# A change to a kernel

A Trainium2 kernel in Tile. Each change is traced through the code before it is run; then its result is given, and at the end why.

## The inputs

From the reference program:

~~~python
D_MODEL = 1024
BATCH = 1
SEQ = 256
DEPTH = 2
MIX_WIDTH = D_MODEL
ATTN_WIDTH = MIX_WIDTH // 2
HGRN_WIDTH = MIX_WIDTH - ATTN_WIDTH
HEAD_DIM = 64
N_ATTN_HEADS = ATTN_WIDTH // HEAD_DIM
HGRN_EXPAND = 64
N_HGRN_HEADS = HGRN_WIDTH // HGRN_EXPAND
HGRN_VDIM = HGRN_WIDTH // N_HGRN_HEADS
DILATED_PATTERNS = ((128, 1), (512, 4), (2048, 16))
ATTN_BLOCK = 128
HGRN_CHUNK = 64
ROPE_THETA = 10000.0
N_EXPERTS = 16
N_GROUPS = 4
EXPERTS_PER_GROUP = N_EXPERTS // N_GROUPS
TOP_K = 2
D_FF_EXPERT = 512
RMS_EPS = 1e-6
IN_COLS = 3 * ATTN_WIDTH + 4 * HGRN_WIDTH
kernel_name = 'hybrid_dilated_attn_hgrn2_grouped_moe_adaln'
_drawn_inputs = setup_inputs
def setup_inputs(seed: int = 0) -> dict:
    key = jax.random.key(seed)
    ks = jax.random.split(key, 16)
    D, E, F = D_MODEL, N_EXPERTS, D_FF_EXPERT
    offsets = jax.random.randint(ks[2], (BATCH, 1), 0, 1024, dtype=jnp.int32)
    positions = (offsets + jnp.arange(SEQ, dtype=jnp.int32)[None, :]).astype(jnp.int32)
    return {
        'x': jax.random.normal(ks[0], (BATCH, SEQ, D), jnp.float32),
        'c': jax.random.normal(ks[1], (BATCH, D), jnp.float32),
        'positions': positions,
        'w_in': jax.random.normal(ks[3], (DEPTH, D, IN_COLS), jnp.float32) * D ** -0.5,
        'w_out': jax.random.normal(ks[4], (DEPTH, MIX_WIDTH, D), jnp.float32) * MIX_WIDTH ** -0.5,
        'attn_norm': 1.0 + 0.05 * jax.random.normal(ks[5], (DEPTH, ATTN_WIDTH), jnp.float32),
        'hgrn_norm': 1.0 + 0.05 * jax.random.normal(ks[6], (DEPTH, HGRN_WIDTH), jnp.float32),
        'lb_params': 0.5 * jax.random.normal(ks[7], (DEPTH, HGRN_WIDTH), jnp.float32),
        'ada_w': jax.random.normal(ks[8], (DEPTH, D, 6 * D), jnp.float32) * (0.5 * D ** -0.5),
        'ada_b': 0.02 * jax.random.normal(ks[9], (DEPTH, 6 * D), jnp.float32),
        'w_router': jax.random.normal(ks[10], (D, E), jnp.float32) * D ** -0.5,
        'b_router': 0.01 * jax.random.normal(ks[11], (E,), jnp.float32),
        'w_gate': jax.random.normal(ks[12], (DEPTH, E, D, F), jnp.float32) * D ** -0.5,
        'w_up': jax.random.normal(ks[13], (DEPTH, E, D, F), jnp.float32) * D ** -0.5,
        'w_down': jax.random.normal(ks[14], (DEPTH, E, F, D), jnp.float32) * F ** -0.5,
        'final_norm': 1.0 + 0.05 * jax.random.normal(ks[15], (D,), jnp.float32),
    }
def setup_inputs(seed=0):
    import zlib
    import numpy as np
    out = dict(_drawn_inputs(seed))
    spreads = {}
    factors = {'hgrn_norm': 2.862, 'lb_params': 4.71}
    for name, (base, spread) in spreads.items():
        noise = np.random.default_rng([zlib.crc32(name.encode()), seed]).standard_normal(out[name].shape)
        drawn = base * np.exp(spread * noise) if base else spread * noise
        out[name] = __import__('jax').numpy.asarray(drawn.astype(out[name].dtype))
    for name, factor in factors.items():
        out[name] = (out[name] * factor).astype(out[name].dtype)
    return out
~~~

## The kernel

This version passes the check below. Parts that the changes do not touch are left out, as marked.

~~~python
from contextlib import ExitStack
import concourse.bass as bass
import concourse.tile as tile
from concourse import mybir
from concourse._compat import with_exitstack
F32 = mybir.dt.float32
I32 = mybir.dt.int32
F32R = mybir.dt.float32r
AF = mybir.ActivationFunctionType
ALU = mybir.AluOpType
AX = mybir.AxisListType
P = 128
D = 1024
S = 256
L = 2
NE = 16
FF = 512
EPS = 1e-6
BIG = 1000.0
SHARES = ((96, 32), (96, 32), (96, 32), (64, 64), (64, 64), (64, 64), (64, 64))
MIX_SLOTS = 8
MOE_EXTRA = 7
HOLD_FROM = 7
SPLIT_BUFS = 4
TWO_PI = 6.283185307179586
C_ID = 0
C_ONE = 128
C_INVF = 256
C_EARLY = 288
C_BIAS = 288
C_U = 672
C_IOTA = 800
C_LM = 1056
C_LO = 1504
C_UP = 1520
C_KEY = 1536
C_NUM = 1552
C_CAP = 1568
C_POW = 1584
C_N = 1600
class Ring:
    def __init__(self, tc, pool, nslots):
        self.nc = tc.nc
        self.free = []
        self.extra = set()
        self.bound = 0
        self.gate = 0
        self.hold = False
        self.specs = []
        self.issued = []
        self.n_issued = 0
        self.count = 0
        self.add(pool, nslots)
    def add(self, pool, n, extra=False):
        for _ in range(n):
            key = (pool, f"w{self.count}")
            self.count += 1
            self.free.append(key)
            if extra:
                self.extra.add(key)
    def pump(self):
        while self.n_issued < len(self.specs) and not self.hold:
            keys = [k for k in self.free if self.n_issued < self.bound or k not in self.extra]
            if not keys or self.n_issued >= self.gate:
                break
            key = keys[0]
            self.free.remove(key)
            pool, tag = key
            label, width, src = self.specs[self.n_issued]
            t = pool.tile([P, 2048], F32, tag=tag, name=f"{tag}_{self.n_issued}")
            v = t.rearrange("p (a b) -> p a b", b=width)
            self.nc.sync.dma_start(v, src() if callable(src) else src)
            self.issued.append((key, label, v))
            self.n_issued += 1
    def drop_extra(self):
        assert all(k in self.free for k in self.extra)
        self.free = [k for k in self.free if k not in self.extra]
        self.extra = set()
    def take(self, label):
        for i, (key, lab, v) in enumerate(self.issued):
            if lab == label:
                del self.issued[i]
                return key, v
        raise KeyError(label)
    def release(self, key):
        self.free.append(key)
        self.pump()
HF, HQ, AQ, AK, AV, HI, HG = 4, 3, 0, 1, 2, 5, 6
@with_exitstack
def tile_trunk(ctx: ExitStack, tc: tile.TileContext, x, c, positions, w_in, w_out, attn_norm,
# ... lines 91 to 93 left out
    pe, ve, ac, gp = nc.tensor, nc.vector, nc.scalar, nc.gpsimd
    cp = ctx.enter_context(tc.tile_pool(name="cp", bufs=1))
    mp = ctx.enter_context(tc.tile_pool(name="mp", bufs=1))
    wp = ctx.enter_context(tc.tile_pool(name="wp", bufs=1))
    pp = ctx.enter_context(tc.tile_pool(name="pp", bufs=2, space=bass.MemoryType.PSUM))
    ps_n = [0]
    def psum(tag):
        ps_n[0] += 1
        return pp.tile([P, 512], F32, tag=tag, name=f"{tag}_{ps_n[0]}")
    ring = Ring(tc, wp, MIX_SLOTS)
    lp = ctx.enter_context(tc.tile_pool(name="lp", bufs=1))
    def spec8(label, src):
        v = src.rearrange("(p j) f -> p j f", j=8)
        return [(label + (h,), 512, v[:, 4 * h:4 * h + 4, :]) for h in range(2)]
    def spec4(label, src, perm):
        v = src.rearrange(perm, p=P)
        return [(label + (h,), 1024, v[:, 2 * h:2 * h + 2, :]) for h in range(2)]
    def add_ada(l, b):
        ring.specs += spec8(("ada", l, b), ada_w[l, :, b * 512:(b + 1) * 512])
    ORDER = (HF, HQ, AQ, AK, AV, HI, HG)
    ADA_AFTER = {HF: ((1, 4),), HQ: (), AQ: ((1, 5),), AK: ((1, 6),), AV: ((1, 7),), HI: ((1, 8),), HG: ((1, 9),)}
    COL_AFTER = {HF: (), HQ: (), AQ: (0,), AK: (1,), AV: (2,), HI: (3,), HG: ()}
    expert = {}
    def expert_spec(nm, w, l, g, i, h):
        def src():
            if g == 0:
                v = w[l, i]
            else:
                v = w[l, bass.ds(expert[l](g, i), 1)].rearrange("o a b -> (o a) b")
            if nm == "d":
                return v.rearrange("(p j) d -> p j d", j=4)[:, 2 * h:2 * h + 2, :]
            return v.rearrange("(p j) f -> p j f", j=8)[:, 4 * h:4 * h + 4, :]
        return ((nm, l, g, i, h), 1024 if nm == "d" else 512, src)
# ... lines 127 to 150 left out
    cs = cp.tile([P, C_N], F32, name="cs")
    X = cp.tile([P, 2, D], F32, name="X")
    cT = cp.tile([P, 8], F32, name="cT")
    brow = cp.tile([P, 512], F32, name="brow")
    posi = cp.tile([P, 2], I32, name="posi")
    wr = cp.tile([P, 8, NE], F32, name="wr")
    br = cp.tile([P, NE], F32, name="br")
    prow = cp.tile([32, P], F32, name="prow")
    pcol = cp.tile([P, 24], F32, name="pcol")
# ... lines 160 to 174 left out
    ring.pump()
    sy.dma_start(cs[:, C_EARLY:C_N], cst[:, C_EARLY:C_N])
    sy.dma_start(wr, w_router.rearrange("(p j) e -> p j e", j=8))
    with nc.allow_non_contiguous_dma(reason="small parameter columns"):
        sy.dma_start(br, b_router[None, :].to_broadcast([P, NE]))
    ring.gate = gates[0]
    lbp = pcol[:, 0:8].rearrange("p (l g) -> p l g", l=L)
    gains = pcol[:, 8:24].rearrange("p (k l g) -> p k l g", k=2, l=L)
    ident = cs[:, C_ID:C_ID + 128]
    abias = cs[:, C_BIAS:C_BIAS + 384]
    umat = cs[:, C_U:C_U + 128]
    ones = cs[:, C_ONE:C_ONE + 128]
    iota = cs[:, C_IOTA:C_IOTA + 256]
    invf = cs[:, C_INVF:C_INVF + 32]
    lm = cs[:, C_LM:C_LM + 448].bitcast(I32).rearrange("p (l t) -> p l t", l=7)
    lo4 = cs[:, C_LO:C_LO + 16].rearrange("p (i j) -> p i j", j=4)
    up4 = cs[:, C_UP:C_UP + 16].rearrange("p (i j) -> p i j", j=4)
    keyc = cs[:, C_KEY:C_KEY + 16]
    num = cs[:, C_NUM:C_NUM + 16]
    caps = cs[:, C_CAP:C_CAP + 16]
    pow2 = cs[:, C_POW:C_POW + 16]
    mhalf = cp.tile([P, 4], F32, name="mhalf")
    gp.memset(mhalf, -0.5)
    cact = cp.tile([P, 8], F32, name="cact")
    cz = cp.tile([P, 8, 32], F32, name="cz")
    gp.memset(cz, 0.0)
    ac.activation(cact, cT, AF.Sigmoid)
    ve.tensor_tensor(cact, cact, cT, op=ALU.mult)
    ve.tensor_copy(cz[:, :, 0], cact)
    lb = cp.tile([P, L, 4], F32, name="lb")
    oml = cp.tile([P, L, 4], F32, name="oml")
    def lower_bounds():
        pst = psum("mm")
        pe.transpose(pst[:, 0:24], prow[0:24, :], ident[0:24, 0:24])
        ve.tensor_copy(pcol, pst[:, 0:24])
        tmp4 = cp.tile([P, 4], F32, name="tmp4")
        mx4 = cp.tile([P, 4], F32, name="mx4")
# ... lines 212 to 223 left out
    cosf = cp.tile([P, 2, 64], F32, name="cosf")
    sinf = cp.tile([P, 2, 64], F32, name="sinf")
    def rope_tables():
        posf = cp.tile([P, 2], F32, name="posf")
        ang = cp.tile([P, 2, 32], F32, name="ang")
        kk = cp.tile([P, 2, 32], F32, name="kk")
        ve.tensor_copy(posf, posi)
        for tt in range(2):
            ve.tensor_scalar(ang[:, tt, :], invf, posf[:, tt:tt + 1], None, op0=ALU.mult)
        magic = 12582912.0
        ve.tensor_scalar(kk, ang, 1.0 / TWO_PI, magic, op0=ALU.mult, op1=ALU.add)
        ve.tensor_scalar(kk, kk, magic, None, op0=ALU.subtract)
        for cc in (6.28125, 0.0019350051879882812, 3.019916050561733e-07):
            ve.scalar_tensor_tensor(ang, kk, -cc, ang, op0=ALU.mult, op1=ALU.add)
# ... lines 238 to 240 left out
        ac.activation(kk, ang, AF.Sin, scale=0.5)
        ve.tensor_tensor(kk, kk, kk, op=ALU.mult)
        ve.tensor_scalar(cosf[:, :, 0:32], kk, -2.0, 1.0, op0=ALU.mult, op1=ALU.add)
        ve.tensor_copy(cosf[:, :, 32:64], cosf[:, :, 0:32])
        ve.tensor_scalar(sinf[:, :, 0:32], sinf[:, :, 32:64], -1.0, None, op0=ALU.mult)
    mcol = cp.tile([P, 2, 8], F32, name="mcol")
    modB = {}
    ssum = cp.tile([P, 4], F32, name="ssum")
    rstd = cp.tile([P, 4], F32, name="rstd")
    def rsqrt_of(dst, src, n):
        gp.tensor_scalar(dst, src, 1.0 / n, EPS, op0=ALU.mult, op1=ALU.add)
        gp.tensor_tensor(dst, dst, mhalf[:, :dst.shape[1]], op=ALU.pow)
    def ada_rows(l, b, tag):
        ps = psum(tag)
        for r in range(2):
            key, w = ring.take(("ada", l, b, r))
            for t in range(4):
                pe.matmul(ps[32 * t:32 * t + 32, :], cz[:, r * 4 + t, :], w[:, t, :], start=(r == 0), stop=(r == 1),
                          tile_position=(0, 32 * t))
            ring.release(key)
        acc = mp.tile([P, 512], F32, tag="acc", name=f"acc{l}_{b}")
        k = l * 12 + b
        ve.scalar_tensor_tensor(acc, brow, ident[:, k:k + 1], ps, op0=ALU.mult, op1=ALU.add)
        return acc
    def ada_init(l, b, tag, eng):
        acc = mp.tile([P, 512], F32, tag=tag, name=f"{tag}{l}_{b}")
        k = l * 12 + b
        eng.tensor_scalar(acc, brow, ident[:, k:k + 1], None, op0=ALU.mult)
        return acc
    def ada_rows_ve(l, b):
        acc = ada_init(l, b, "accn", ve)
        for r in range(2):
            key, w = ring.take(("ada", l, b, r))
            for t in range(4):
                j = r * 4 + t
                ve.scalar_tensor_tensor(acc, w[:, t, :], cact[:, j:j + 1], acc, op0=ALU.mult, op1=ALU.add)
                if t == 3:
                    ring.release(key)
                yield
        ada_col(b, acc, "at")
        yield
    def ada_rows_ap(l, b, out):
        acc = ada_init(l, b, "acc", gp)
        for r in range(2):
            key, w = ring.take(("ada", l, b, r))
            for t in range(4):
                j = r * 4 + t
                ac.activation(w[:, t, :], w[:, t, :], AF.Copy, scale=cact[:, j:j + 1])
                gp.tensor_tensor(acc, acc, w[:, t, :], op=ALU.add)
                if t == 3:
                    ring.release(key)
                yield
        out.append(acc)
    def ada_col(b, acc, tag):
        pst = psum(tag)
        w, half = b // 2, b % 2
        av = acc.rearrange("k (m e) -> k m e", e=8)
        hs = slice(64 * half, 64 * half + 64)
        for j in range(8):
            pe.matmul(pst[hs, j:j + 1], av[:, :, j], ones[:, 0:1], start=True, stop=True,
                      tile_position=(0, 64 * half))
        ve.tensor_scalar(mcol[hs, w, :], pst[hs, 0:8], float(w), None, op0=ALU.add)
    def ada_cols(l):
        prev = None
        for b in range(4):
            acc = ada_rows(l, b, "at")
            if prev is not None:
                ada_col(*prev, "mm")
            prev = (b, acc)
        ada_col(*prev, "mm")
    def ada_block(l, b, pool, on_pe):
        w, half = b // 2 - 2, b % 2
        if half == 0:
            modB[w] = pool.tile([P, D], F32, tag=f"mod{w % 3}", name=f"mod{w}_{l}")
        if on_pe:
            acc = ada_rows(l, b, "at")
            yield
        else:
            box = []
            yield from ada_rows_ap(l, b, box)
            acc = box[0]
        ps = psum("at")
        pe.matmul(ps, ones, acc, start=True, stop=True)
        dst = modB[w][:, half * 512:(half + 1) * 512]
        if w == 2:
            ve.tensor_scalar(dst, ps, 1.0, None, op0=ALU.add)
        else:
            ac.activation(dst, ps, AF.Copy)
        yield
    def rms_stat(junk, tt):
        ac.activation(junk, X[:, tt, :], AF.Square, accum_out=ssum[:, tt:tt + 1])
        rsqrt_of(rstd[:, tt:tt + 1], ssum[:, tt:tt + 1], D)
    def rms_hat(dst, tt):
        rms_stat(dst[:, tt, :], tt)
        ac.activation(dst[:, tt, :], X[:, tt, :], AF.Copy, scale=rstd[:, tt:tt + 1])
    halves = ((0, 64, 0), (64, 128, 1))
    def mixing(l, sp, carry):
        xh = mp.tile([P, 2, D], F32, tag="h", name=f"xh{l}")
        pss = [psum(t) for t in ("tr", "tr", "hg", "hg")]
        for tt in range(2):
            rms_hat(xh, tt)
            for j in range(8):
                o = (j % 2) * 256 + tt * 128
                pe.transpose(pss[j // 2][:, o:o + 128], xh[:, tt, j::8], ident)
        if l == 0:
            rope_tables()
            lower_bounds()
            ada_cols(0)
        F = sp.tile([P, 4, S], F32, tag="F", name="F")
        K = sp.tile([P, 4, S], F32, tag="K", name="K")
        Q = sp.tile([P, 4, 2, S], F32, tag="Q", name="Q")
        VG = mp.tile([P, 2048], F32, tag="h", name=f"VG{l}")
        Vh = VG[:, 0:1024].rearrange("p (t e) -> p t e", t=2)
        G = VG[:, 1024:2048].rearrange("p (g t) -> p g t", g=4)
        V = sp.tile([P, 2, 512], F32, tag="V", name="V")
        QT = sp.tile([P, 4, 2, S], F32, tag="QT", name="QT")
        KT = sp.tile([P, 4, S], F32, tag="KT", name="KT")
        ST0 = sp.tile([P, 8, S], F32, tag="ST0", name="ST0")
        ST1 = sp.tile([P, 8, P], F32, tag="ST1", name="ST1")
# ... lines 360 to 364 left out
        pieces = [(("in", l, b, h), j, 0, j == 3) for b in ORDER for h in range(2) for j in range(4)]
        pieces += [(("out", l, 0, h), j, c0, j == 1 and c0 == 512) for h in range(2) for j in range(2) for c0 in (0, 512)]
        pieces += [(("out", l, 1, h), j, c0, j == 1 and c0 == 512) for c0 in (0, 512) for h in range(2) for j in range(2)]
        held = {}
        n_split = [0]
        def split_next():
# ... lines 371 to 377 left out
            key, wt = held[lab]
            src = wt[:, j, c0:c0 + 512]
            hi = lp.tile([P, 512], F32R, tag="whi", bufs=SPLIT_BUFS, name="whi")
            lo = lp.tile([P, 512], F32R, tag="wlo", bufs=SPLIT_BUFS, name="wlo")
            ac.activation(hi, src, AF.Copy)
            (gp if i % 3 == 2 else ve).tensor_tensor(lo, src, hi.bitcast(F32), op=ALU.subtract)
            splits.append((hi, lo))
            if last:
                ring.release(key)
        def next_split(ahead=True):
            if not splits:
                split_next()
            r = splits.pop(0)
            if ahead:
                split_next()
            return r
        for _ in range(SPLIT_BUFS - 1):
            split_next()
        hH = lp.tile([P, 8, S], F32R, tag="hH", name="hH")
        hL = lp.tile([P, 8, S], F32R, tag="hL", name="hL")
        for j in range(8):
            ps = pss[j // 2][:, (j % 2) * 256:(j % 2) * 256 + 256]
            if j % 2 == 0:
                t32 = lp.tile([P, 2, S], F32, tag="rt1", bufs=2, name="t32")
# ... lines 402 to 406 left out
        def mm3(ps, aH, aL, bH, bL, first, last):
            pe.matmul(ps, aH, bH, start=first, stop=False)
            pe.matmul(ps, aH, bL, start=False, stop=False)
            pe.matmul(ps, aL, bH, start=False, stop=last)
        def chan_major():
            pss = [psum("mm"), psum("mm")]
            for j in range(8):
                hi, lo = next_split()
                for cg in range(4):
                    cc = slice(cg * 128, (cg + 1) * 128)
                    o = pss[cg // 2][:, (cg % 2) * 256:(cg % 2) * 256 + 256]
                    mm3(o, hi[:, cc], lo[:, cc], hH[:, j, :], hL[:, j, :], j == 0 and cg % 2 == 0, j == 7 and cg % 2 == 1)
                if j < 7:
                    yield None
            yield [ps.rearrange("p (i t) -> p i t", i=2) for ps in pss]
        def tok_major():
            pss = [psum("mm"), psum("mm")]
            for j in range(8):
                hi, lo = next_split()
                for tt in range(2):
                    tk = slice(tt * 128, (tt + 1) * 128)
                    mm3(pss[tt], hH[:, j, tk], hL[:, j, tk], hi, lo, j == 0, j == 7)
                if j < 7:
                    yield None
            yield pss
        def rotary_store(pss, which):
            raws = []
            for tt in range(2):
                t1 = lp.tile([P, 8, 64], F32, tag="rt1", bufs=2, name="rt1")
                ac.activation(t1, pss[tt].rearrange("p (h e) -> p h e", e=64), AF.Copy)
                raws.append(t1)
            for tt in range(2):
                t1 = raws[tt]
                t2 = sp.tile([P, 8, 64], F32, tag="rt2", bufs=2, name="rt2")
# ... lines 441 to 493 left out
        def rotaries():
            for which in range(2):
                while len(state.get("rot", ())) <= which:
                    yield
                for _ in state["rot"][which]:
                    yield
            state["qk"] = True
        def hgrn_scores():
# ... lines 502 to 517 left out
            for lv in range(7):
                h = 1 << lv
                nb = 64 // h
                ntot = sp.tile([P, 4, S // (2 * h)], F32, tag=f"tot{lv}", name=f"tot{lv}") if lv < 6 else None
# ... lines 522 to 554 left out
        AT = sp.tile([P, 4, S], F32, tag="AT", name="AT")
        rng = ((0, 128), (128, 384))
        def attention():
# ... lines 558 to 561 left out
            def finish(hh, sc, po):
# ... lines 563 to 566 left out
                et = sp.tile([P, 384], F32, tag="et", bufs=2, name="et")
# ... lines 568 to 576 left out
            for hh in range(9):
                if hh < 8:
# ... lines 579 to 582 left out
                    sc = sp.tile([P, 384], F32, tag="sc", bufs=2, name="sc")
                    mx = sp.tile([P, 2], F32, tag="mx", bufs=2, name="mx")
                    dn = sp.tile([P, 2], F32, tag="dn", bufs=2, name="dn")
# ... lines 586 to 620 left out
        def ada_rest():
            for i, b in enumerate(ORDER):
                for pe_, a in ADA_AFTER[b]:
                    while n_split[0] < 8 * i + 8:
                        yield
                    yield from ada_block(l, a, mp, pe_)
        def ada_next():
            for i, b in enumerate(ORDER):
                for a in COL_AFTER[b]:
                    while n_split[0] < 8 * i + 8:
                        yield
                    yield from ada_rows_ve(l + 1, a)
        def run(gens):
            gens = list(gens)
            while gens:
                gens = [g for g in gens if next(g, gens) is not gens]
# ... lines 637 to 645 left out
        after = sp.tile([P, 1], F32, tag="mx", bufs=2, name="after")
        ve.tensor_scalar(after, state["dn"][:, 0:1], 0.0, 1.0, op0=ALU.mult, op1=ALU.add)
        ac.activation(G, G, AF.Sigmoid, scale=after)
        MH = lp.tile([P, 8, S], F32R, tag="hH", name="MH")
        ML = lp.tile([P, 8, S], F32R, tag="hL", name="ML")
        M32 = sp.tile([P, 4, S], F32, tag="Q", name="M32")
# ... lines 652 to 655 left out
        sqA = sp.tile([P, 4, S], F32, tag="F", name="sqA")
        sqR = sp.tile([P, 4, S], F32, tag="K", name="sqR")
# ... lines 658 to 670 left out
        carry.update(MH=MH, ML=ML, mm3=mm3, next_split=next_split)
    def out_proj(l, MH, ML, mm3, next_split):
        def add_x(ps, tt, hf, k, eng):
            ds_ = slice(hf * 512, (hf + 1) * 512)
            u = lp.tile([P, 512], F32, tag="rt1", bufs=2, name="u")
            ve.scalar_tensor_tensor(u, ps, rstd[:, k:k + 1], modB[0][:, ds_], op0=ALU.mult, op1=ALU.mult)
            eng.tensor_tensor(X[:, tt, ds_], X[:, tt, ds_], u, op=ALU.add)
        pss = [psum(t) for t in ("mm", "mm", "at", "at")]
        for cg in range(4):
            for hf in range(2):
                hi, lo = next_split()
                for tt in range(2):
                    tk = slice(tt * 128, (tt + 1) * 128)
                    mm3(pss[tt * 2 + hf], MH[:, cg, tk], ML[:, cg, tk], hi, lo, cg == 0, cg == 3)
        for tt in range(2):
            for hf in range(2):
                add_x(pss[tt * 2 + hf], tt, hf, tt, gp)
        for hf in range(2):
            ws = [next_split(False) for cg in range(4)]
            pss = [psum("mm") for tt in range(2)]
            for tt in range(2):
                tk = slice(tt * 128, (tt + 1) * 128)
                for cg, (hi, lo) in enumerate(ws):
                    mm3(pss[tt], MH[:, 4 + cg, tk], ML[:, 4 + cg, tk], hi, lo, cg == 0, cg == 3)
                if hf == 1:
                    yield "mm", tt
                add_x(pss[tt], tt, hf, 2 + tt, ve)
                if hf == 1:
                    yield "x", tt
    def router_logits(h2T, tt, lt):
        tk = slice(tt * 128, (tt + 1) * 128)
        ps = psum("at")
        for j in range(8):
            pe.matmul(ps[0:16, 0:128], wr[:, j, :], h2T[:, j, tk], start=(j == 0), stop=(j == 7))
        ac.activation(lt[:, tk], ps[0:16, 0:128], AF.Copy)
    def router(lt, sp):
        pt = psum("tr")
        for tt in range(2):
            pe.transpose(pt[:, tt * 16:(tt + 1) * 16], lt[:, tt * 128:(tt + 1) * 128], ident[0:16, 0:16])
        def t(shape, name):
            return sp.tile([P] + shape, F32, tag=name, name=name)
        e = t([8, 4], "e")
        ef = e.rearrange("p (t g) i -> p t (g i)", t=2)
        m2 = t([2, 1], "m2")
        ve.tensor_tensor(ef, pt[:, 0:32].rearrange("p (t e) -> p t e", t=2),
                         br[:, None, :].to_broadcast([P, 2, 16]), op=ALU.add)
        ve.tensor_reduce(m2[:, :, 0], ef, axis=AX.X, op=ALU.max)
        ve.tensor_tensor(ef, ef, m2.to_broadcast([P, 2, 16]), op=ALU.subtract)
        ac.activation(e, e, AF.Exp)
        ve.tensor_reduce(m2[:, :, 0], ef, axis=AX.X, op=ALU.add)
        ve.reciprocal(m2, m2)
        ve.tensor_tensor(ef, ef, m2.to_broadcast([P, 2, 16]), op=ALU.mult)
        def ranks(v, n, nm):
            a4, b4 = t([n, 4, 4], nm + "a"), t([n, 4, 4], nm + "b")
            r = t([n, 4], nm + "r")
            vj = v[:, :, None, :].to_broadcast([P, n, 4, 4])
            vi = v[:, :, :, None].to_broadcast([P, n, 4, 4])
            ve.tensor_tensor(a4, vj, vi, op=ALU.is_ge)
            ve.tensor_tensor(b4, vj, vi, op=ALU.is_gt)
            ve.tensor_tensor(a4, a4, lo4[:, None].to_broadcast([P, n, 4, 4]), op=ALU.mult)
            ve.tensor_tensor(b4, b4, up4[:, None].to_broadcast([P, n, 4, 4]), op=ALU.mult)
            ve.tensor_tensor(a4, a4, b4, op=ALU.add)
            ve.tensor_reduce(r, a4, axis=AX.X, op=ALU.add)
            return r
        sel = t([8, 4], "sel")
        cw = t([8, 4], "cw")
        r4 = ranks(e, 8, "q")
        ve.tensor_scalar(sel, r4, 1.5, None, op0=ALU.is_lt)
        ve.tensor_tensor(cw, e, sel, op=ALU.mult)
        gs = t([8], "gs")
        ve.tensor_reduce(gs, cw, axis=AX.X, op=ALU.add)
        rg = ranks(gs.rearrange("p (t g) -> p t g", t=2), 2, "g").rearrange("p t g -> p (t g)")
        gsel = t([8, 1], "gsel")
        ve.tensor_scalar(gsel[:, :, 0], rg, 0.5, None, op0=ALU.is_lt)
        ve.tensor_tensor(sel, sel, gsel.to_broadcast([P, 8, 4]), op=ALU.mult)
        rk = t([2, 16], "rk")
        sf = sel.rearrange("p (t g) i -> p t (g i)", t=2)
        pk = psum("at")
        pe.matmul(pk[:, 0:16], umat, sf[:, 0, :], start=True, stop=True)
        pe.matmul(pk[:, 16:32], ones, sf[:, 0, :], start=True, stop=False)
        pe.matmul(pk[:, 16:32], umat, sf[:, 1, :], start=False, stop=True)
        pe.matmul(pk[:, 32:48], ones, sf[:, 0, :], start=True, stop=False)
        pe.matmul(pk[:, 32:48], ones, sf[:, 1, :], start=False, stop=True)
        gr = t([8, 1], "gr")
        ve.reciprocal(gr[:, :, 0], gs)
        ve.tensor_tensor(gr, gr, gsel, op=ALU.mult)
        ve.tensor_tensor(cw, cw, gr.to_broadcast([P, 8, 4]), op=ALU.mult)
        ve.scalar_tensor_tensor(rk, sf, -BIG, pk[:, 0:32].rearrange("p (t e) -> p t e", t=2), op0=ALU.mult,
                                op1=ALU.add)
        cwf = cw.rearrange("p (t g) i -> p t (g i)", t=2)
        def order():
            n = 14
            cnt = t([16], "cnt")
            key = t([16], "key")
            ve.tensor_copy(cnt, pk[:, 32:48])
            ve.scalar_tensor_tensor(key, cnt, 16.0, keyc, op0=ALU.mult, op1=ALU.add)
            cmp_ = t([n, n], "cmp")
            ke = key[:, 2:16]
            ve.tensor_tensor(cmp_, ke[:, None, :].to_broadcast([P, n, n]), ke[:, :, None].to_broadcast([P, n, n]),
                             op=ALU.is_gt)
            r = t([n, 1], "r")
            ve.tensor_reduce(r[:, :, 0], cmp_, axis=AX.X, op=ALU.add)
            oh = t([n, n], "oh")
            ve.tensor_tensor(oh, r.rearrange("p e o -> p o e").to_broadcast([P, n, n]),
                             num[:, 0:n, None].to_broadcast([P, n, n]), op=ALU.is_equal)
            ve.tensor_tensor(cmp_, oh, num[:, None, 2:16].to_broadcast([P, n, n]), op=ALU.mult)
            idf = t([n], "idf")
            ve.tensor_reduce(idf, cmp_, axis=AX.X, op=ALU.add)
            idi = sp.tile([P, n], I32, tag="idi", name="idi")
            ve.tensor_copy(idi, idf)
            rp = t([2, n], "rp")
            wp_ = t([2, n], "wp_")
            for dst, src in ((rp, rk), (wp_, cwf)):
                for tt in range(2):
                    ve.tensor_tensor(cmp_, oh, src[:, tt:tt + 1, 2:16].to_broadcast([P, n, n]), op=ALU.mult)
                    ve.tensor_reduce(dst[:, tt, :], cmp_, axis=AX.X, op=ALU.add)
            return cnt, oh, idi, rp, wp_
        def excess(cnt, oh):
# ... lines 789 to 792 left out
            codei = sp.tile([P, 2], I32, tag="codei", name="codei")
            cmp_ = t([n, n], "cmp")
            ve.tensor_copy(cap, caps)
            ve.tensor_tensor(cmp_, oh, caps[:, 2:16, None].to_broadcast([P, n, n]), op=ALU.mult)
            ve.tensor_reduce(cap[:, 2:16], cmp_.rearrange("p k e -> p e k"), axis=AX.X, op=ALU.add)
            ve.tensor_tensor(bits[:, 0, :], cnt, cap, op=ALU.is_gt)
            ve.scalar_tensor_tensor(bits[:, 1, :], cap, 128.0, cnt, op0=ALU.add, op1=ALU.is_lt)
            ve.tensor_tensor(bits, bits, pow2[:, None, :].to_broadcast([P, 2, 16]), op=ALU.mult)
            ve.tensor_reduce(codef, bits, axis=AX.X, op=ALU.add)
            ve.tensor_copy(codei, codef)
            return cap, codei
        return rk, cwf, order, excess
    def norm2(l, h2T, lt, steps):
        h2 = mp.tile([P, 2, D], F32, tag="h", name=f"h2{l}")
        def head(tt):
            rms_stat(h2[:, tt, :], tt)
            ve.scalar_tensor_tensor(h2[:, tt, :], X[:, tt, :], rstd[:, tt:tt + 1], modB[2], op0=ALU.mult,
                                    op1=ALU.mult)
            ve.tensor_tensor(h2[:, tt, :], h2[:, tt, :], modB[1], op=ALU.add)
        def turn(tt):
            for jq in range(2):
                ps = psum("tr")
                for i in range(4):
                    pe.transpose(ps[:, i * 128:(i + 1) * 128], h2[:, tt, 4 * jq + i::8], ident)
                dst = h2T[:, 4 * jq:4 * jq + 4, tt * 128:(tt + 1) * 128]
                (ac.copy if jq or tt == 0 else ve.tensor_copy)(dst, ps.rearrange("p (i t) -> p i t", i=4))
            router_logits(h2T, tt, lt)
        for what, tt in steps:
            if what == "x":
                head(tt)
                if tt == 1:
                    turn(1)
            elif tt == 1:
                turn(0)
        return h2
    def moe(l, sp, h2, lt):
        hH = lp.tile([P, 2, D], F32R, tag="hH", name="h2H")
        hL = lp.tile([P, 2, D], F32R, tag="hL", name="h2L")
        rk, cw, order, excess = router(lt, sp)
        def one_hot(dst, cols, parts, base=0):
            for tt in range(2):
                for (a, b), col in zip(parts, cols):
                    ve.tensor_scalar(dst[:, tt, a:b], iota[:, base:base + b - a], col[:, tt:tt + 1], None,
                                     op0=ALU.is_equal)
        def wide(n, cols, name):
            return [lp.tile([P, 512 // cols, cols], F32, tag="whi", bufs=SPLIT_BUFS, name=name) for _ in range(n)]
        def work(shape, dt, name):
            return lp.tile([P] + shape, dt, tag="wlo", bufs=SPLIT_BUFS, name=name)
        def gather_one(Pm):
            hg = wide(2, P, "hg")
            for jb in range(2):
                ps = psum("tr")
                for jj in range(4):
                    for tt in range(2):
                        pe.matmul(ps[:, jj * 128:(jj + 1) * 128], h2[:, tt, jb * 4 + jj::8], Pm[:, tt, :].bitcast(F32),
                                  start=(tt == 0), stop=(tt == 1))
                (ac.copy if jb else ve.tensor_copy)(hg[jb], ps.rearrange("p (j s) -> p j s", j=4))
            return [hg[j // 4][:, j % 4, :] for j in range(8)]
        def gather_two(Pm):
# ... lines 852 to 863 left out
        def slots(Pm, wcols, parts):
            Pf = Pm.bitcast(F32)
            sc = lp.tile([P, S], F32R, tag="rt1", bufs=2, name="scat")
            cws = sp.tile([P, 1], F32, tag="cws", bufs=2, name="cws")
# ... lines 868 to 877 left out
        def tiles(parts):
            r = []
            for i, (a, b) in enumerate(parts):
                while a < b:
                    n = next(n for n in (128, 64, 32) if a % n == 0 and a + n <= b)
                    r.append((i, a, n))
                    a += n
            return r
        def mm_tiles(ps, lhs, ws, ts_, first, last):
            for i, a, n in ts_:
                pe.matmul(ps[a:a + n, :], lhs[:, a:a + n], ws[i], start=first, stop=last,
                          tile_position=(0, a) if n < 128 else None)
        def proj(ps, hg, w, ts_):
            for j in range(8):
                mm_tiles(ps, hg[j], [w[j // 4][i][:, j % 4, :] for i in range(len(w[0]))], ts_, j == 0, j == 7)
        def gate(hg, wg, ts_):
            pg = psum("mm")
            proj(pg, hg, wg, ts_)
            a = work([FF], F32, "a")
            ac.activation(a, pg, AF.Silu)
            return a
        def up(hg, wu, a, ts_, fill=None):
            pu = psum("mm")
            proj(pu, hg, wu, ts_)
            ve.tensor_tensor(a, a, pu, op=ALU.mult)
            if fill:
                fill()
            pt = psum("tr")
            for jj in range(4):
                pe.transpose(pt[:, jj * 128:(jj + 1) * 128], a[:, jj::4], ident)
            aT = work([4, P], F32, "aT")
            ac.activation(aT, pt.rearrange("p (j s) -> p j s", j=4), AF.Copy)
            return aT
        def down(aT, wd, ts_):
            pss = [psum("hg"), psum("hg")]
            for jj in range(4):
                for hf in range(2):
                    ws = [w[:, jj % 2, hf * 512:(hf + 1) * 512] for w in wd[jj // 2]]
                    mm_tiles(pss[hf], aT[:, jj, :], ws, ts_, jj == 0, jj == 3)
            return pss
        def weigh(yy, ps, cws, hf):
            u = mp.tile([P, 512], F32, tag="accn", name="u")
            ve.scalar_tensor_tensor(u, ps, cws, modB[3][:, hf * 512:(hf + 1) * 512], op0=ALU.mult, op1=ALU.mult)
            ac.activation(yy[:, 0, :], u, AF.Copy)
            ve.tensor_tensor(yy[:, 1, :], u, yy[:, 0, :].bitcast(F32), op=ALU.subtract)
        def scatter(yy, sc, hf, tt):
            ds_ = slice(hf * 512, (hf + 1) * 512)
            ps = psum("at")
            for i in range(2):
                pe.matmul(ps, sc[:, tt * 128:(tt + 1) * 128], yy[:, i, :], start=(i == 0), stop=(i == 1))
            ve.tensor_tensor(X[:, tt, ds_], X[:, tt, ds_], ps, op=ALU.add)
        def take4(nm, g):
            r = [[ring.take((nm, l, g, i, h)) for i in range(2)] for h in range(2)]
            return [k for row in r for k, _ in row], [[v for _, v in row] for row in r]
        even = ((0, 64), (64, 128))
        cols = {0: ([rk[:, :, e] for e in range(2)], [cw[:, :, e] for e in range(2)], even)}
        Pm0 = work([2, P], F32R, "Pm0")
        one_hot(Pm0, cols[0][0], even)
        hgs = {0: gather_one(Pm0)}
        cnt, oh, idi, rp, wp_ = order()
        expert[l] = lambda g, i: nc.sync.value_load(idi[0:1, (13 - (g - 1) if i else g - 1):][:, 0:1], min_val=2, max_val=15)
        ring.gate = gates[l + 1] if l + 1 < L else len(ring.specs)
        ring.pump()
        for q in range(7):
            n = SHARES[q][0]
            cols[q + 1] = ([rp[:, :, k] for k in (q, 13 - q)], [wp_[:, :, k] for k in (q, 13 - q)],
                           ((0, n), (n, 128)))
        for tt in range(2):
            ac.activation(hH[:, tt, :], h2[:, tt, :], AF.Copy)
            gp.tensor_tensor(hL[:, tt, :], h2[:, tt, :], hH[:, tt, :].bitcast(F32), op=ALU.subtract)
        for b in (10, 11):
            for _ in ada_block(l, b, mp, True):
                pass
        sl = {0: slots(Pm0, cols[0][1], even)}
        cap, codei = excess(cnt, oh)
        prev = None
        for g in range(8):
# ... lines 955 to 979 left out
            yy = mp.tile([P, 2, 2, 512], F32R, tag="h", name="yy")
# ... lines 981 to 985 left out
            def fin(yy, sc):
                for tt in range(2):
                    for hf in range(2):
                        scatter(yy[:, hf], sc, hf, tt)
# ... lines 990 to 993 left out
        with tc.If(code[0] > 0):
            ve.tensor_tensor(rk, rk, cap[:, None, :].to_broadcast([P, 2, 16]), op=ALU.subtract)
            for e in range(NE):
                with tc.If(((code[0] >> e) & 1) > 0):
                    ws = {}
                    for nm, w in (("g", w_gate), ("u", w_up), ("d", w_down)):
# ... lines 1000 to 1003 left out
                        for h in range(2):
                            t_ = sp.tile([P, 2048], F32, tag=ring_tags[len(ws) * 2 - 2 + h], name="wx")
# ... lines 1006 to 1008 left out
                    def more(p):
# ... lines 1010 to 1024 left out
                        for hf, ps in enumerate(down(aT_, ws["d"], ts_)):
                            yy_ = mp.tile([P, 2, 512], F32R, tag="h", name="yyx")
                            weigh(yy_, ps, cws_, hf)
                            for tt in range(2):
                                scatter(yy_, sc_, hf, tt)
                    more(0)
                    with tc.If(((code[1] >> e) & 1) > 0):
                        more(1)
    for l in range(L):
        carry = {}
        with tc.tile_pool(name=f"mix{l}", bufs=1) as sp:
            mixing(l, sp, carry)
        with tc.tile_pool(name=f"moe{l}", bufs=1) as sp:
            ring.bound = bounds[l]
            ring_tags = [f"w{ring.count + i}" for i in range(MOE_EXTRA)]
            ring.add(sp, MOE_EXTRA - 1, True)
            ring.pump()
            lt = mp.tile([16, S], F32, tag="lt", name=f"lt{l}")
            h2T = sp.tile([P, 8, S], F32, tag=ring_tags[-1], name="h2T")
            h2 = norm2(l, h2T, lt, out_proj(l, **carry))
            ring.add(sp, 1, True)
            ring.pump()
            moe(l, sp, h2, lt)
            ring.drop_extra()
            ring.hold = False
            ring.pump()
    xo = mp.tile([P, 2, D], F32, tag="h", name="xo")
    fn = mp.tile([P, D], F32, tag="mod0", name="fn")
    ac.dma_start(fn, final_norm[None, :].to_broadcast([P, D]))
    ov = out[0].rearrange("(t p) d -> p t d", p=P)
    for tt in range(2):
# ... lines 1056 to 1058 left out
def _caps():
    caps = [64] * 16
    for q in range(7):
        caps[2 + q], caps[15 - q] = SHARES[q]
    return caps
def _constants():
    import numpy as np
    cst = np.zeros((P, C_N), np.float32)
    cst[:, C_ID:C_ID + 128] = np.eye(128)
    p = np.arange(128)[:, None]
    def bias(q, k):
        d = q - k
        n = ((d >= 0) & (d <= 128)).astype(int) + ((d >= 0) & (d % 4 == 0)) + ((d >= 0) & (d % 16 == 0))
        return np.where(n > 0, 8.0 * np.log(np.maximum(n, 1)), -1e30)
    cst[:, C_BIAS:C_BIAS + 128] = bias(p, np.arange(128)[None, :])
    cst[:, C_BIAS + 128:C_BIAS + 384] = bias(p + 128, np.arange(256)[None, :])
    cst[:, C_U:C_U + 128] = (p < np.arange(128)[None, :])
    cst[:, C_ONE:C_ONE + 128] = 1.0
    cst[:, C_IOTA:C_IOTA + 256] = np.arange(256)[None, :] - BIG
    cst[:, C_INVF:C_INVF + 32] = (10000.0 ** (-np.arange(32) / 32.0))[None, :]
    lm = np.zeros((P, 7, 64), np.float32)
    s = np.arange(128)
    for lv in range(7):
        h = 1 << lv
        for b in range(64 // h):
            lm[:, lv, b * h:(b + 1) * h] = ((s // h) == 2 * b)[:, None]
    cst[:, C_LM:C_LM + 448] = lm.reshape(P, 448)
    i, j = np.arange(4)[:, None], np.arange(4)[None, :]
    cst[:, C_LO:C_LO + 16] = (j < i).reshape(-1)
    cst[:, C_UP:C_UP + 16] = (j > i).reshape(-1)
    cst[:, C_KEY:C_KEY + 16] = 15 - np.arange(16)
    cst[:, C_NUM:C_NUM + 16] = np.arange(16)
    cst[:, C_CAP:C_CAP + 16] = _caps()
    cst[:, C_POW:C_POW + 16] = 2.0 ** np.arange(16)
    return cst
_INS = ['x', 'c', 'positions', 'w_in', 'w_out', 'attn_norm', 'hgrn_norm', 'lb_params', 'ada_w', 'ada_b',
        'w_router', 'b_router', 'w_gate', 'w_up', 'w_down', 'final_norm']
_OUTS = [((1, 256, 1024), 'float32')]
def kernel(**inputs):
# ... lines 1098 to 1101 left out
    from concourse.bass_utils import run_bass_kernel_spmd as _run
    nc = _bacc.Bacc("TRN2", target_bir_lowering=False, num_devices=1)
    arrays, args = {}, []
    cst = _constants()
    named = [(n, _np.ascontiguousarray(inputs[n])) for n in _INS] + [("cst", cst)]
    for name, a in named:
        arrays[f"in_{name}_dram"] = a
        args.append(nc.dram_tensor(f"in_{name}_dram", a.shape, _mybir.dt.from_np(a.dtype), kind="ExternalInput").ap())
    for i, (shape, dtype) in enumerate(_OUTS):
        dt = _mybir.dt.from_np(_np.dtype(dtype))
        args.append(nc.dram_tensor(f"out_{i}_dram", shape, dt, kind="ExternalOutput").ap())
# ... lines 1113 to 1118 left out
~~~

## The check

Each version is built for the chip and then run in the instruction-level simulator with its race detector on. The run must end, and the outputs must be finite and agree with the reference within bounds. A version can fail by a data race, a semaphore race, a deadlock, NaN or inf, wrong values, a read of memory that it has not written, or a refusal by the build. The simulator fills memory that was never written with NaN and refuses most reads of bytes that still belong to an earlier tile. Tile gives a tile its slot at its first write; tiles of one tag take their slots in the order in which the code first writes them, while other ready work may be reordered; a deadlock over slots is found when the kernel is built. The race detector takes semaphore waits and drains, with what follows from them, as order. Queue order serves between TensorE's matmuls and transposes, except in the row-tile case below; on another engine it does not order a compute instruction's write after an earlier compute instruction's read, whatever the distance. It also counts as data races, when nothing orders them, two engines on one PSUM bank and 32-partition quadrant, reads included; two matmuls from different row tiles of one tiling mode into one bank and quadrant; and two Pool instructions in which different Q7 cores both read or both write the same 16 partitions, the cores being counted from each operand's start partition. A wait on an engine's compute instruction covers its earlier compute instructions. Most reads of SBUF or PSUM bytes last written under another tensor's name are refused, padding included.

## Change 1, to the kernel above

~~~diff
--- before.py
+++ after.py
@@ -32,7 +32,7 @@
 C_IOTA = 800
 C_LM = 1056
 C_LO = 1504
-C_UP = 1520
+C_LIM = 1520
 C_KEY = 1536
 C_NUM = 1552
 C_CAP = 1568
@@ -188,7 +188,8 @@
     invf = cs[:, C_INVF:C_INVF + 32]
     lm = cs[:, C_LM:C_LM + 448].bitcast(I32).rearrange("p (l t) -> p l t", l=7)
     lo4 = cs[:, C_LO:C_LO + 16].rearrange("p (i j) -> p i j", j=4)
-    up4 = cs[:, C_UP:C_UP + 16].rearrange("p (i j) -> p i j", j=4)
+    lim2 = cs[:, C_LIM:C_LIM + 4]
+    lim1 = cs[:, C_LIM + 4:C_LIM + 8]
     keyc = cs[:, C_KEY:C_KEY + 16]
     num = cs[:, C_NUM:C_NUM + 16]
     caps = cs[:, C_CAP:C_CAP + 16]
@@ -243,7 +244,7 @@
         ve.tensor_scalar(cosf[:, :, 0:32], kk, -2.0, 1.0, op0=ALU.mult, op1=ALU.add)
         ve.tensor_copy(cosf[:, :, 32:64], cosf[:, :, 0:32])
         ve.tensor_scalar(sinf[:, :, 0:32], sinf[:, :, 32:64], -1.0, None, op0=ALU.mult)
-    mcol = cp.tile([P, 2, 8], F32, name="mcol")
+    mcol = cp.tile([P, 4, 8], F32, name="mcol")
     modB = {}
     ssum = cp.tile([P, 4], F32, name="ssum")
     rstd = cp.tile([P, 4], F32, name="rstd")
@@ -293,13 +294,13 @@
         out.append(acc)
     def ada_col(b, acc, tag):
         pst = psum(tag)
-        w, half = b // 2, b % 2
+        w, half = {0: 0, 1: 1, 3: 2, 4: 3}[b // 2], b % 2
         av = acc.rearrange("k (m e) -> k m e", e=8)
         hs = slice(64 * half, 64 * half + 64)
         for j in range(8):
             pe.matmul(pst[hs, j:j + 1], av[:, :, j], ones[:, 0:1], start=True, stop=True,
                       tile_position=(0, 64 * half))
-        ve.tensor_scalar(mcol[hs, w, :], pst[hs, 0:8], float(w), None, op0=ALU.add)
+        ve.tensor_scalar(mcol[hs, w, :], pst[hs, 0:8], float(w % 2), None, op0=ALU.add)
     def ada_cols(l):
         prev = None
         for b in range(4):
@@ -326,6 +327,8 @@
             ve.tensor_scalar(dst, ps, 1.0, None, op0=ALU.add)
         else:
             ac.activation(dst, ps, AF.Copy)
+        if w in (1, 2):
+            ada_col(b, acc, "at")
         yield
     def rms_stat(junk, tt):
         ac.activation(junk, X[:, tt, :], AF.Square, accum_out=ssum[:, tt:tt + 1])
@@ -380,7 +383,7 @@
             hi = lp.tile([P, 512], F32R, tag="whi", bufs=SPLIT_BUFS, name="whi")
             lo = lp.tile([P, 512], F32R, tag="wlo", bufs=SPLIT_BUFS, name="wlo")
             ac.activation(hi, src, AF.Copy)
-            (gp if i % 3 == 2 else ve).tensor_tensor(lo, src, hi.bitcast(F32), op=ALU.subtract)
+            (gp if i % 3 == 2 and i < 56 else ve).tensor_tensor(lo, src, hi.bitcast(F32), op=ALU.subtract)
             splits.append((hi, lo))
             if last:
                 ring.release(key)
@@ -692,65 +695,76 @@
                 tk = slice(tt * 128, (tt + 1) * 128)
                 for cg, (hi, lo) in enumerate(ws):
                     mm3(pss[tt], MH[:, 4 + cg, tk], ML[:, 4 + cg, tk], hi, lo, cg == 0, cg == 3)
-                if hf == 1:
-                    yield "mm", tt
                 add_x(pss[tt], tt, hf, 2 + tt, ve)
-                if hf == 1:
-                    yield "x", tt
-    def router_logits(h2T, tt, lt):
-        tk = slice(tt * 128, (tt + 1) * 128)
-        ps = psum("at")
-        for j in range(8):
-            pe.matmul(ps[0:16, 0:128], wr[:, j, :], h2T[:, j, tk], start=(j == 0), stop=(j == 7))
-        ac.activation(lt[:, tk], ps[0:16, 0:128], AF.Copy)
-    def router(lt, sp):
-        pt = psum("tr")
+    def router_weights(sp):
+        wrs = sp.tile([P, 8, NE], F32, tag="wrs", name="wrs")
+        wrt = sp.tile([P, 8, NE], F32, tag="wrt", name="wrt")
+        lcon = sp.tile([P, NE], F32, tag="lcon", name="lcon")
+        ve.tensor_tensor(wrs, wr, mcol[:, 3, :, None].to_broadcast([P, 8, NE]), op=ALU.mult)
+        ve.tensor_tensor(wrt, wr, mcol[:, 2, :, None].to_broadcast([P, 8, NE]), op=ALU.mult)
+        ve.tensor_reduce(lcon, wrt.rearrange("p j e -> p e j"), axis=AX.X, op=ALU.add)
+        ps = psum("tr")
+        pe.matmul(ps[:, 0:NE], ones, lcon, start=True, stop=True)
+        ve.tensor_tensor(lcon, ps[:, 0:NE], br, op=ALU.add)
+        return wrs, lcon
+    def norm2(l, xT, wrs):
+        h2 = mp.tile([P, 2, D], F32, tag="h", name=f"h2{l}")
+        lg = psum("at")
         for tt in range(2):
-            pe.transpose(pt[:, tt * 16:(tt + 1) * 16], lt[:, tt * 128:(tt + 1) * 128], ident[0:16, 0:16])
+            tk = slice(tt * 128, (tt + 1) * 128)
+            for jq in range(2):
+                ps = psum("tr")
+                for i in range(4):
+                    pe.transpose(ps[:, i * 128:(i + 1) * 128], X[:, tt, 4 * jq + i::8], ident)
+                (ac.copy if jq else ve.tensor_copy)(xT[:, 4 * jq:4 * jq + 4, tk], ps.rearrange("p (i t) -> p i t", i=4))
+            for j in range(8):
+                pe.matmul(lg[:, tt * NE:(tt + 1) * NE], xT[:, j, tk], wrs[:, j, :], start=(j == 0), stop=(j == 7))
+            rms_stat(h2[:, tt, :], tt)
+        for tt in range(2):
+            ve.scalar_tensor_tensor(h2[:, tt, :], X[:, tt, :], rstd[:, tt:tt + 1], modB[2], op0=ALU.mult,
+                                    op1=ALU.mult)
+            ve.tensor_tensor(h2[:, tt, :], h2[:, tt, :], modB[1], op=ALU.add)
+        return h2, lg
+    def router(lg, lcon, sp):
         def t(shape, name):
             return sp.tile([P] + shape, F32, tag=name, name=name)
         e = t([8, 4], "e")
         ef = e.rearrange("p (t g) i -> p t (g i)", t=2)
         m2 = t([2, 1], "m2")
-        ve.tensor_tensor(ef, pt[:, 0:32].rearrange("p (t e) -> p t e", t=2),
-                         br[:, None, :].to_broadcast([P, 2, 16]), op=ALU.add)
+        for tt in range(2):
+            ve.scalar_tensor_tensor(ef[:, tt, :], lg[:, tt * NE:(tt + 1) * NE], rstd[:, tt:tt + 1], lcon, op0=ALU.mult,
+                                    op1=ALU.add)
         ve.tensor_reduce(m2[:, :, 0], ef, axis=AX.X, op=ALU.max)
         ve.tensor_tensor(ef, ef, m2.to_broadcast([P, 2, 16]), op=ALU.subtract)
         ac.activation(e, e, AF.Exp)
         ve.tensor_reduce(m2[:, :, 0], ef, axis=AX.X, op=ALU.add)
         ve.reciprocal(m2, m2)
         ve.tensor_tensor(ef, ef, m2.to_broadcast([P, 2, 16]), op=ALU.mult)
-        def ranks(v, n, nm):
+        def ahead(v, n, nm, limit):
             a4, b4 = t([n, 4, 4], nm + "a"), t([n, 4, 4], nm + "b")
             r = t([n, 4], nm + "r")
             vj = v[:, :, None, :].to_broadcast([P, n, 4, 4])
             vi = v[:, :, :, None].to_broadcast([P, n, 4, 4])
             ve.tensor_tensor(a4, vj, vi, op=ALU.is_ge)
-            ve.tensor_tensor(b4, vj, vi, op=ALU.is_gt)
             ve.tensor_tensor(a4, a4, lo4[:, None].to_broadcast([P, n, 4, 4]), op=ALU.mult)
-            ve.tensor_tensor(b4, b4, up4[:, None].to_broadcast([P, n, 4, 4]), op=ALU.mult)
-            ve.tensor_tensor(a4, a4, b4, op=ALU.add)
-            ve.tensor_reduce(r, a4, axis=AX.X, op=ALU.add)
+            ve.tensor_tensor(b4, a4, a4.rearrange("p n i j -> p n j i"), op=ALU.subtract)
+            ve.tensor_reduce(r, b4, axis=AX.X, op=ALU.add)
+            ve.tensor_tensor(r, r, limit[:, None, :].to_broadcast([P, n, 4]), op=ALU.is_lt)
             return r
-        sel = t([8, 4], "sel")
         cw = t([8, 4], "cw")
-        r4 = ranks(e, 8, "q")
-        ve.tensor_scalar(sel, r4, 1.5, None, op0=ALU.is_lt)
+        sel = ahead(e, 8, "q", lim2)
         ve.tensor_tensor(cw, e, sel, op=ALU.mult)
         gs = t([8], "gs")
         ve.tensor_reduce(gs, cw, axis=AX.X, op=ALU.add)
-        rg = ranks(gs.rearrange("p (t g) -> p t g", t=2), 2, "g").rearrange("p t g -> p (t g)")
-        gsel = t([8, 1], "gsel")
-        ve.tensor_scalar(gsel[:, :, 0], rg, 0.5, None, op0=ALU.is_lt)
+        gsel = ahead(gs.rearrange("p (t g) -> p t g", t=2), 2, "g", lim1).rearrange("p t g -> p (t g)")[:, :, None]
         ve.tensor_tensor(sel, sel, gsel.to_broadcast([P, 8, 4]), op=ALU.mult)
         rk = t([2, 16], "rk")
         sf = sel.rearrange("p (t g) i -> p t (g i)", t=2)
+        sa = sel.rearrange("p g i -> p (g i)")
         pk = psum("at")
-        pe.matmul(pk[:, 0:16], umat, sf[:, 0, :], start=True, stop=True)
-        pe.matmul(pk[:, 16:32], ones, sf[:, 0, :], start=True, stop=False)
-        pe.matmul(pk[:, 16:32], umat, sf[:, 1, :], start=False, stop=True)
-        pe.matmul(pk[:, 32:48], ones, sf[:, 0, :], start=True, stop=False)
-        pe.matmul(pk[:, 32:48], ones, sf[:, 1, :], start=False, stop=True)
+        pe.matmul(pk[:, 0:32], umat, sa, start=True, stop=False)
+        pe.matmul(pk[:, 16:48], ones, sa, start=False, stop=False)
+        pe.matmul(pk[:, 32:48], ones, sf[:, 0, :], start=False, stop=True)
         gr = t([8, 1], "gr")
         ve.reciprocal(gr[:, :, 0], gs)
         ve.tensor_tensor(gr, gr, gsel, op=ALU.mult)
@@ -802,33 +816,10 @@
             ve.tensor_copy(codei, codef)
             return cap, codei
         return rk, cwf, order, excess
-    def norm2(l, h2T, lt, steps):
-        h2 = mp.tile([P, 2, D], F32, tag="h", name=f"h2{l}")
-        def head(tt):
-            rms_stat(h2[:, tt, :], tt)
-            ve.scalar_tensor_tensor(h2[:, tt, :], X[:, tt, :], rstd[:, tt:tt + 1], modB[2], op0=ALU.mult,
-                                    op1=ALU.mult)
-            ve.tensor_tensor(h2[:, tt, :], h2[:, tt, :], modB[1], op=ALU.add)
-        def turn(tt):
-            for jq in range(2):
-                ps = psum("tr")
-                for i in range(4):
-                    pe.transpose(ps[:, i * 128:(i + 1) * 128], h2[:, tt, 4 * jq + i::8], ident)
-                dst = h2T[:, 4 * jq:4 * jq + 4, tt * 128:(tt + 1) * 128]
-                (ac.copy if jq or tt == 0 else ve.tensor_copy)(dst, ps.rearrange("p (i t) -> p i t", i=4))
-            router_logits(h2T, tt, lt)
-        for what, tt in steps:
-            if what == "x":
-                head(tt)
-                if tt == 1:
-                    turn(1)
-            elif tt == 1:
-                turn(0)
-        return h2
-    def moe(l, sp, h2, lt):
+    def moe(l, sp, h2, lg, lcon):
         hH = lp.tile([P, 2, D], F32R, tag="hH", name="h2H")
         hL = lp.tile([P, 2, D], F32R, tag="hL", name="h2L")
-        rk, cw, order, excess = router(lt, sp)
+        rk, cw, order, excess = router(lg, lcon, sp)
         def one_hot(dst, cols, parts, base=0):
             for tt in range(2):
                 for (a, b), col in zip(parts, cols):
@@ -932,7 +923,8 @@
         even = ((0, 64), (64, 128))
         cols = {0: ([rk[:, :, e] for e in range(2)], [cw[:, :, e] for e in range(2)], even)}
         Pm0 = work([2, P], F32R, "Pm0")
-        one_hot(Pm0, cols[0][0], even)
+        ve.tensor_tensor(Pm0.rearrange("p t (e s) -> p t e s", e=2), iota[:, None, None, 0:64].to_broadcast([P, 2, 2, 64]),
+                         rk[:, :, 0:2, None].to_broadcast([P, 2, 2, 64]), op=ALU.is_equal)
         hgs = {0: gather_one(Pm0)}
         cnt, oh, idi, rp, wp_ = order()
         expert[l] = lambda g, i: nc.sync.value_load(idi[0:1, (13 - (g - 1) if i else g - 1):][:, 0:1], min_val=2, max_val=15)
@@ -1039,12 +1031,13 @@
             ring_tags = [f"w{ring.count + i}" for i in range(MOE_EXTRA)]
             ring.add(sp, MOE_EXTRA - 1, True)
             ring.pump()
-            lt = mp.tile([16, S], F32, tag="lt", name=f"lt{l}")
-            h2T = sp.tile([P, 8, S], F32, tag=ring_tags[-1], name="h2T")
-            h2 = norm2(l, h2T, lt, out_proj(l, **carry))
+            xT = sp.tile([P, 8, S], F32, tag=ring_tags[-1], name="xT")
+            wrs, lcon = router_weights(sp)
+            out_proj(l, **carry)
+            h2, lg = norm2(l, xT, wrs)
             ring.add(sp, 1, True)
             ring.pump()
-            moe(l, sp, h2, lt)
+            moe(l, sp, h2, lg, lcon)
             ring.drop_extra()
             ring.hold = False
             ring.pump()
@@ -1085,7 +1078,8 @@
     cst[:, C_LM:C_LM + 448] = lm.reshape(P, 448)
     i, j = np.arange(4)[:, None], np.arange(4)[None, :]
     cst[:, C_LO:C_LO + 16] = (j < i).reshape(-1)
-    cst[:, C_UP:C_UP + 16] = (j > i).reshape(-1)
+    cst[:, C_LIM:C_LIM + 4] = np.arange(4) - 1.5
+    cst[:, C_LIM + 4:C_LIM + 8] = np.arange(4) - 2.5
     cst[:, C_KEY:C_KEY + 16] = 15 - np.arange(16)
     cst[:, C_NUM:C_NUM + 16] = np.arange(16)
     cst[:, C_CAP:C_CAP + 16] = _caps()
~~~

### Trace

**1. The diff, in order.**
- `C_UP` becomes `C_LIM`; `up4` gives way to `lim2`, `lim1`, each 4 columns of `cs`.
- `mcol` grows from [P,2,8] to [P,4,8].
- `ada_col` maps `b // 2` by a dict and adds `float(w % 2)`; `ada_block` calls it for `w in (1, 2)` on an `at` bank.
- `split_next` sends pieces with i >= 56 to VectorE.
- `out_proj` loses its yields.
- `router_weights` is new: tags `wrs`, `wrt`, `lcon`, one `tr` bank.
- `norm2` transposes raw `X` into `xT`, with logits in `lg` (an `at` bank).
- `router` takes `lg`, `lcon`; `ranks` becomes `ahead`, whose output tile is the selection; the tiles `sel` and `gsel` go; `pk` is built by three matmuls.
- `Pm0` is made by one `tensor_tensor`.
- The main loop and the constants follow.

**2. Constants.** Are `lim2` and `lim1` written before use? The columns 1520 to 1527 lie inside `cs[:, C_EARLY:C_N]`, which one DMA fills. The remaining 8 of the old 16 are zero and unread.

**3. `mcol` and `ada_col`.** b=0 gives w=0, add 0; b=2 gives w=1, add 1; b=6 and 7 give w=2, add 0; b=8 and 9 give w=3, add 1. In `ada_block`, w = b//2 - 2, so b=6,7 is 1 (shift, `modB[1]`) and b=8,9 is 2 (scale, `modB[2]`, add 1.0). Blocks 4, 5, 10 and 11 have w of 0 or 3 and never reach the dict with 2 or 5. Is `acc` still live at the call? It is the same handle that `pe.matmul(ps, ones, acc, ...)` read, and the next `acc` tile comes only with a later block. The index layout holds: partition 64*half + m and column e mean channel 8p + e, which matches `wr` loaded as `(p j) e`.

**4. `out_proj`.** With the last yields gone it is a plain function, and `out_proj(l, **carry)` runs at the call. `add_x` still runs for every tt and hf. `router_weights` is called before it; its `mcol` writers were emitted in `mixing`, so the reads follow them.

**5. `router_weights` and `norm2`.** Are the operands legal? `wrs` is an SBUF product with a broadcast [P,8,1]. `ve.tensor_tensor(lcon, ps[:, 0:NE], br, ...)` has one PSUM input. The ones matmul of `lcon` sums all partitions into each row. In `lg`, tt=0 fills columns 0:16 and closes, then tt=1 starts in columns 16:32. That second start clears written bits but not data, as the Trainium skill's PSUM page says, and nothing accumulates onto 0:16 afterwards. The logits are rstd * (X · wrs) + lcon, which equals the modulated norm times `wr`, plus bias. This agrees with the old route.

**6. `pk`.** First matmul, start: columns 0:16 = umat·sf0 and 16:32 = umat·sf1. Second, no start, 16:48 from `ones`, `sa`: 16:32 has bits set, so ones·sf0 is added; 32:48 has clear bits, so ones·sf1 overwrites. Third adds ones·sf0 to 32:48. The three ranges equal the old five-matmul values; a clear bit overwrites, as that page states.

**7. `ahead` arithmetic.** For row i, `b4` sums L[i,j] - L[j,i], where L[i,j] = (j<i)(vj >= vi). The old rank is that sum plus 3 - i. Rank < 1.5 becomes sum < i - 1.5, and rank < 0.5 becomes sum < i - 2.5. Both constants match.

**8. Tags in `router`.** The helper is `sp.tile([P] + shape, F32, tag=name, name=name)`, and `sp` is `moe{l}` with `bufs=1`. Each tag therefore has one slot. Which tags do the two `ahead` calls use? `ahead(e, 8, "q", lim2)` makes `qa`, `qb`, `qr`; `sel` is the tile `qr`. `ahead(..., 2, "g", lim1)` makes `ga`, `gb` and `r = t([n, 4], nm + "r")`, tag `gr`. The returned view, reshaped to [P,8,1], is `gsel`.

Further down stands `gr = t([8, 1], "gr")`: the same tag and one slot, 8 floats per partition in both cases. Was this name shared before? Yes, but `rg` was last read by `ve.tensor_scalar(gsel[:, :, 0], rg, 0.5, ...)`, and `gsel` had its own tag. So the old tile was finished before `gr` was first written.

Now the order is:
- `ve.tensor_tensor(sel, sel, gsel.to_broadcast(...))` reads the first `gr` tile;
- `ve.reciprocal(gr[:, :, 0], gs)` is the first write of the second `gr` tile and needs its slot;
- `ve.tensor_tensor(gr, gr, gsel, op=ALU.mult)` reads the first `gr` tile, and the second too.

The slot is freed only when every accessor of the first tile has run, the last of them being that multiply. The multiply reads what the reciprocal writes, and the reciprocal waits for the slot. The cycle is closed, with no second buffer to break it.

**9. Could the cycle be avoided?** The slot is given at first write, so the reciprocal cannot proceed early; nor can the multiply be moved ahead of it, because `gr` is its input. No scheduling order helps, and l=0 already meets it.

**10. The rest.** `Pm0`: `iota[..., 0:64]` against `rk[:, :, 0:2, None]` gives the two halves of 64 as before. `lg` is one of the two `at` banks and is read before `pk` is consumed; `pk` takes the other. The `split_next` routing only shifts an engine; parts of that function are left out, but the changed line is printed. No operand here is plainly refused.

**11. Weighing.** The arithmetic rewrites hold. The certain fault on every schedule is the one-slot tag `gr`, held by `gsel` while the new `gr` needs it; it should surface while the kernel is being built, as a deadlock over slots, before any simulated value. The forecast is a deadlock.

Verdict before the run: it deadlocks (chance of passing: 3 in 100).

### Result

The version deadlocked.

~~~text
DeadlockException: Deadlock detected!
Tile gr_2131 (needed by I-2132, InstReciprocal from kernel.py::769) is waiting for a slot of tag 'gr' (without tag= or offset=, a tile's tag is its name) of pool 'moe0' (bufs=1); all of that tag's slots are held by gr_2119.
Tile cmp_2269 (needed by I-2271, InstTensorTensor from kernel.py::810) is waiting for a slot of tag 'cmp' (without tag= or offset=, a tile's tag is its name) of pool 'moe0' (bufs=1); all of that tag's slots are held by cmp_2164.
Tile hg_139_2750 (needed by I-2752, InstMatmult from kernel.py::879) is waiting for a slot of tag 'hg' of pool 'pp' (bufs=2); all of that tag's slots are held by hg_125_2450, hg_126_2451.
Tile a_2853 (needed by I-2854, InstActivation from kernel.py::888) is waiting for a slot of tag 'wlo' of pool 'lp' (bufs=4); all of that tag's slots are held by Pm0_2136, Pm1_2410, Pm2_2684, aT_2638.
Tile w13_85_2784 (needed by I-2794, InstDMACopy from kernel.py::72) is waiting for a slot of tag 'w13' of pool 'moe0' (bufs=1); all of that tag's slots are held by w13_70_2377.
If the tiles on a line above must be live at the same time, raise bufs= for their tag or give some of them another tag.
  line 1107, in kernel: with _tile.TileContext(nc) as tc:
~~~

## Trying a fix

Step 8 found this: gr_2131, awaited by InstReciprocal I-2132, is the weight tile, and gr_2119, holding moe0's only slot, is the selection from `ahead`. Both live at once, so the weight tile needs its own tag; the other four lines follow from the stall.

~~~diff
--- before.py
+++ after.py
@@ -766,5 +766,5 @@
         pe.matmul(pk[:, 16:48], ones, sa, start=False, stop=False)
         pe.matmul(pk[:, 32:48], ones, sf[:, 0, :], start=False, stop=True)
-        gr = t([8, 1], "gr")
+        gr = t([8, 1], "gw")
         ve.reciprocal(gr[:, :, 0], gs)
         ve.tensor_tensor(gr, gr, gsel, op=ALU.mult)
~~~

The reciprocal gets a free slot, so the multiply by `gsel` can run and release the selection. The tag `gw` adds 32 bytes per partition. Against the passing kernel, `wrs`, `wrt`, `lcon`, `gw` and the larger `mcol` add 1184, while `lt`, `sel` and `gsel` return 1184, so space should hold. No printed tag is `gw`. What remains is a hidden second fault: the reassociated logits could flip a near tie in the routing, which seems unlikely. Chance of passing: 87 in 100.

The patched version stopped with an error in the simulator.

~~~text
RuntimeError: I-2129: start=False matmul into at_111_2127 accumulates into some of its elements and overwrites others (their has_written bits differ): an earlier matmul of the group wrote a different footprint
~~~

### A second try, on top of the first

The slot deadlock is gone: the kernel builds, and a fault that it hid now shows. The tile at_111_2127 is `pk` and I-2129 its second matmul, `pe.matmul(pk[:, 16:48], ones, sa, start=False, stop=False)`. The first, with `start=True`, cleared the bank's bits and set them in columns 0:32. So the second finds 16:32 set and 32:48 clear: it would add to one half and overwrite the other. Step 6 counted on exactly that mixture, and the check refuses it in one instruction. A repair can give each matmul a uniform footprint. Splitting the second at column 32 does so and keeps the wide first matmul and the single `start`. In `lg`, each group keeps one footprint, so nothing else printed in the change repeats the slip.

~~~diff
--- before.py
+++ after.py
@@ -764,5 +764,6 @@
         pk = psum("at")
         pe.matmul(pk[:, 0:32], umat, sa, start=True, stop=False)
-        pe.matmul(pk[:, 16:48], ones, sa, start=False, stop=False)
+        pe.matmul(pk[:, 16:32], ones, sf[:, 0, :], start=False, stop=False)
+        pe.matmul(pk[:, 32:48], ones, sf[:, 1, :], start=False, stop=False)
         pe.matmul(pk[:, 32:48], ones, sf[:, 0, :], start=False, stop=True)
         gr = t([8, 1], "gw")
~~~

Columns 16:32 are now wholly set and get ones·sf0 added; columns 32:48 are wholly clear and take ones·sf1, after which the last matmul adds ones·sf0. The sums are small integers, so exact. An all-clear first write without `start` already passes in `chan_major`, for odd `cg`. The run had barely entered the new router, so later values are untested; a near tie in routing stays the main risk. Chance of passing: 86 in 100.

The patched version passed the check.

The pass confirms both edits together on the simulator; nothing was run on a chip. The first patched run had already shown that the tag `gw` ends the slot cycle, and the other waits with it. That run had also gone further than "barely entered the new router": the matmul that it refused reads `sa`, so the softmax and both `ahead` calls had run, though no output had yet been compared. The patch cures the fault: the two `gr` tiles no longer compete for a slot. The split gives up part of the change, since `pk` now takes four matmuls instead of three, still fewer than the original five.

## Why change 1 failed

Two rules decide the deadlock. By the check's description a tile takes its slot at its first write; by the deadlock message, the next tile of the tag waits while the old one holds the only slot, and a tile holds its slot until its last use. Before change 1 the shared tag was harmless, because `rg` was last read into `gsel`, which had its own tag, before the reciprocal.

The error after the first try has a rule of its own, shown by its message: the simulator refuses a matmul without `start`, called as here, whose elements are partly set and partly clear. By the Trainium skill's PSUM page the chip decides element by element, adding where the bit is set and overwriting where it is clear. The wide matmul would therefore have given the same sums there, and on this point only the check objects. The old five matmuls were safe because each range of 16 columns was opened by its own `start`, and any second matmul into it had the same footprint.

On a chip. The build stops while the instructions are being ordered, so no program exists and nothing reaches a chip.

On a chip. The build stops while the instructions are being ordered, so no program exists and nothing reaches a chip.

The trace in hindsight. Step 8 decided the forecast: it names both tiles of tag `gr`, the single slot, and the multiply that reads the old tile after the reciprocal writes the new one. Its count of 8 floats per partition holds for both shapes. Step 9 rightly rules out any reordering.

Step 6 has the sums right by the chip's rule but missed that the simulator refuses the mixture. So step 10's "No operand here is plainly refused" does not cover the second `pk` matmul, and step 11's "The certain fault" was not the only one that the check would raise. The constants of step 7 recount as i - 1.5 and i - 2.5.

Step 4, "its `mcol` writers were emitted in `mixing`", rests on left-out lines where `ada_rest` would be driven. The failing version reached none of the logits of step 5 or the routing of step 10; the patched version keeps both and passes.

To carry over. When an edit returns a helper's tile as a longer-lived value, spell out the tags the helper builds from its prefix and check that no read of that value depends on a later tile that must take the same slot. When matmuls are merged over overlapping columns, check also, for the simulator, that each one without `start` finds its columns all set or all clear.
